# A change to a kernel

A Trainium2 kernel in raw Bass. Each change is traced through the code before it is run; then its result is given, and at the end why.

## The inputs

From the reference program:

~~~python
D_MODEL = 1024
BATCH = 1
SEQ = 1024
DEPTH = 1
HEAD_DIM = 64
FOX_HEADS = 8
DIL_GROUPS = ((128, 1), (512, 4), (2048, 16))
DIL_HEADS_PER_GROUP = 4
DIL_HEADS = DIL_HEADS_PER_GROUP * len(DIL_GROUPS)
D_FF = 4 * D_MODEL
ROPE_THETA = 500000.0
ROPE_DIM = HEAD_DIM // 4
Q_BLOCK = 128
EPS = 1e-6
NEG_INF = -1e30
FOX_W = FOX_HEADS * HEAD_DIM
DIL_W = DIL_HEADS * HEAD_DIM
DIL_OUT_W = DIL_HEADS_PER_GROUP * HEAD_DIM
IN_SPLIT_SIZES = (FOX_W, FOX_W, FOX_W, FOX_HEADS, DIL_W, DIL_W, DIL_W, D_MODEL, D_MODEL)
D_IN = sum(IN_SPLIT_SIZES)
kernel_name = 'hybrid_fox_dilated_gated_block'
_drawn_inputs = setup_inputs
def setup_inputs(seed: int = 0) -> dict:
    key = jax.random.key(seed)
    ks = jax.random.split(key, 12)
    f32 = jnp.float32
    def nrm(k, shape, fan_in):
        return jax.random.normal(k, shape, f32) * (fan_in ** -0.5)
    return {
        'x': jax.random.normal(ks[0], (BATCH, SEQ, D_MODEL), f32),
        'norm_attn_g': 1.0 + 0.02 * jax.random.normal(ks[1], (DEPTH, D_MODEL), f32),
        'w_in': nrm(ks[2], (DEPTH, D_MODEL, D_IN), D_MODEL),
        'b_forget': 2.0 + 0.5 * jax.random.normal(ks[3], (DEPTH, FOX_HEADS), f32),
        'w_branch_a': nrm(ks[4], (DEPTH, FOX_W, D_MODEL), FOX_W),
        'w_branch_b': nrm(ks[5], (DEPTH, DIL_OUT_W, D_MODEL), DIL_OUT_W),
        'w_out': nrm(ks[6], (DEPTH, D_MODEL, D_MODEL), D_MODEL),
        'norm_mlp_g': 1.0 + 0.02 * jax.random.normal(ks[7], (DEPTH, D_MODEL), f32),
        'w_up': nrm(ks[8], (DEPTH, D_MODEL, D_FF), D_MODEL),
        'w_down': nrm(ks[9], (DEPTH, D_FF, D_MODEL), D_FF),
        'norm_final_g': 1.0 + 0.02 * jax.random.normal(ks[10], (D_MODEL,), f32),
    }
def setup_inputs(seed=0):
    import zlib
    import numpy as np
    out = dict(_drawn_inputs(seed))
    spreads = {}
    factors = {'norm_attn_g': 6.822, 'norm_mlp_g': 8.932, 'norm_final_g': 8.483}
    for name, (base, spread) in spreads.items():
        noise = np.random.default_rng([zlib.crc32(name.encode()), seed]).standard_normal(out[name].shape)
        drawn = base * np.exp(spread * noise) if base else spread * noise
        out[name] = __import__('jax').numpy.asarray(drawn.astype(out[name].dtype))
    for name, factor in factors.items():
        out[name] = (out[name] * factor).astype(out[name].dtype)
    return out
~~~

## The kernel

This version passes the check below. Parts that the changes do not touch are left out, as marked.

~~~python
from contextlib import ExitStack
import concourse.bass as bass
from concourse import mybir
ALU = mybir.AluOpType
ACT = mybir.ActivationFunctionType
BF16 = mybir.dt.bfloat16
F32 = mybir.dt.float32
F32R = mybir.dt.float32r
AX_X = mybir.AxisListType.X
P = 128
D = 1024
S = 1024
KC = D // P
HD = 64
HALF = 512
EPS = 1e-6
BIG = 1e30
FOX_HEADS = 8
FOX_W = FOX_HEADS * HD
# ... lines 20 to 22 left out
COL_QB = COL_FA + FOX_HEADS
COL_KB = COL_QB + DIL_W
COL_VB = COL_KB + DIL_W
COL_GA = COL_VB + DIL_W
COL_GB = COL_GA + D
QSCALE = float(HD) ** -0.5
# ... lines 29 to 37 left out
STEPS = 16
BLOCKS = STEPS // 2
MIX = N_DIL + N_FOX
# ... lines 41 to 44 left out
def block_products(n):
# ... lines 46 to 50 left out
    elif n == UP + 1:
# ... lines 52 to 60 left out
PRODUCT = {x: i + 1 for i, x in enumerate(x for n in range(NB + 1) for x in block_products(n))}
# ... lines 62 to 65 left out
A_FORM = {x: i + 1 for i, x in enumerate(A_FORMS)}
# ... lines 67 to 69 left out
H_FORM = {x: i + 1 for i, x in enumerate(H_FORMS)}
Y_ORDER = (4, 5, 6, 7, 0, 1, 2, 3)
D_ORDER = (P1, P6, P2, P5, P7, P4, P3)
D_FORM = {(c, j): 7 * c + i + 1 for c in range(8) for i, j in enumerate(D_ORDER)}
FINAL = [x for n in range(NB - 4, NB + 1) for x in ((n - 1, "22"), (n - 1, "12"), (n - 1, "21"), (n, "11"))
         if NB - 4 <= x[0] < NB]
def final_events(n):
    return [i for i, (q, what) in enumerate(FINAL) if n == (q if what == "11" else q + 1)]
# ... lines 78 to 92 left out
def group_out(t, s):
    return next((g for g, steps in enumerate(group_steps(t)) if s - 1 in steps[-1:]), None)
# ... lines 95 to 133 left out
def group_half(ap, t, half):
    d = dil_of(t) or 1
    if d == 1:
        return ap[:, half * HALF:(half + 1) * HALF]
    n = HALF // d
# ... lines 139 to 142 left out
def build(nc, x, g_attn, w_in, b_forget, w_branch, w_out, g_mlp, w_up, w_down, g_final, rope, f_rows, r_rows, x_mid, hidden, out):
# ... lines 144 to 148 left out
    x_t = x.rearrange("(t p) d -> p t d", p=P)
    out_t = out.rearrange("(t p) d -> p t d", p=P)
    with ExitStack() as ctx:
# ... lines 152 to 158 left out
        hspl = at("hspl", [P, 2, KC, S], F32R, 0)
# ... lines 160 to 163 left out
        tmp = at("tmp", [P, 7, 1024], F32, 168)
        fbias = [at(f"fbias{i}", [P, 2, S], F32, 196 + 8 * i) for i in range(2)]
        q_fox = at("q_fox", [P, 2, 2, 2 * P], F32R, 192)
        pt_odd = at("pt_odd", [P, 2048], F32R, 128)
        up_b = [at(f"up_b{j}", [P, 2, 4, HALF], F32R, 64 + 16 * j) for j in range(3)]
        up_t2 = at("up_t2", [P, 2, 4, HALF], F32, 96)
        up_t13 = [at(f"up_t13_{k}", [P, 2, 2, HALF], F32R, 8 * k) for k in range(4)]
        up_t4b = at("up_t4b", [P, 2, 2, 4, HALF], F32R, 32)
        HI_KB = ((184, 192, 200), (154, 158, 162))
        LO_KB = ((188, 196, 206), (144, 180, 148))
        a_hi_t = [[at(f"a_hi{s}_{b}", [P, 2 + b // 2, HALF], F32R, HI_KB[s][b]) for b in range(3)] for s in range(2)]
        a_lo_t = [[at(f"a_lo{s}_{b}", [P, 2 + b // 2, HALF], F32R, LO_KB[s][b]) for b in range(3)] for s in range(2)]
        a_raw_t = [[at(f"a_raw{s}_{b}", [P, 2 + b // 2, HALF], F32, LO_KB[s][b]) for b in range(3)] for s in range(2)]
        spare = [at(f"spare{i}", [P, 3, HALF], F32, 168 + 6 * i) for i in range(2)]
        FORM_KB = (64, 80, 96, 0, 16, 32, 48)
        dn_b = [at(f"dn_b{j}", [P, 2, 2, 2, HALF], F32R, FORM_KB[j]) for j in range(7)]
        dn_raw = [at(f"dn_raw{j}", [P, 2, 2, 2, HALF], F32, FORM_KB[j]) for j in range(7)]
        f_sq = at("f_sq", [P, 4, HALF], F32, FORM_KB[P1])
# ... lines 182 to 189 left out
        spread_f = sb("spread_f", [P, 2, P], F32)
        spread = sb("spread", [P, 2, P], F32R)
# ... lines 192 to 196 left out
        xstat = sb("xstat", [P, KC], F32)
# ... lines 198 to 200 left out
        warm_c = sb("warm_c", [P, 1], F32)
        eps_c = sb("eps_c", [P, 1], F32)
        bfor = sb("bfor", [P, 1], F32)
        PS = [ctx.enter_context(nc.psum_tensor(f"ps{i}", [P, 1024], F32)) for i in range(4)]
# ... lines 205 to 210 left out
        def pt(B, part):
# ... lines 212 to 214 left out
            elif B % 2:
# ... lines 216 to 224 left out
        k_raw, v_raw = tmp[:, 4, :], tmp[:, 5, :]
        rope_c, rope_s = tmp[:, 0, :], tmp[:, 1, :]
        psc = [PS[0], PS[1]]
        def psp(u, g):
            return (PS[0] if u <= N_DIL and g % 2 else PS[3])[:, HALF:2 * HALF]
        pso = PS[3][:, 0:HALF]
        def o_bank(B):
            if B < BLOCKS * N_DIL:
                return PS[1][:, HALF:HALF + 2 * P] if B % 2 else pso[:, 0:2 * P]
            return pso[:, 0:2 * P]
        inv_bank = pso[0:STEPS, 2 * P:3 * P]
        def score_bias(G, n):
            t, s = divmod(G, STEPS)
            if t >= N_DIL:
                return fbias[t % 2][:, head_of(s), 0:n * P]
# ... lines 240 to 242 left out
        stat_nat = tmp[:, 1, 0:192].rearrange("p (w x c) -> p w x c", w=2, c=4)
        neg_nat, sum_nat = (tmp[:, 1, 96 * w:96 * w + 96].rearrange("p (g c) -> p g c", g=3) for w in range(2))
        mix_e = tmp[:, 1, 192:288].rearrange("p (g c) -> p g c", g=3)
        mix_r = tmp[:, 1, 288:384].rearrange("p (g c) -> p g c", g=3)
        top = tmp[:, 1, 384:416]
        lrow = [tmp[0:8, 0, :], tmp[0:8, 1, :], tmp[0:8, 3, :]]
        inv_wide = tmp[:, 5, :]
# ... lines 250 to 256 left out
        def q_raw(t):
            return tmp[:, 2 + t % 2, :]
        def probs(G):
            if G < STEPS * N_DIL:
                return tmp[:, 6, HALF + (G % 2) * 256:HALF + (G % 2 + 1) * 256]
            return tmp[:, G % 2, :]
# ... lines 263 to 266 left out
        gate0 = (tmp[:, 4, :], tmp[:, 2, :])
        def x_tile(i):
            return keep[:, i * 1024:(i + 1) * 1024]
        forget = [x_tile(i)[0:FOX_HEADS] for i in range(4, 8)]
        left, right = slice(0, HALF), slice(HALF, 2 * HALF)
        def ps_bank(i):
            return PS[i // 2][:, (i % 2) * HALF:(i % 2 + 1) * HALF]
# ... lines 274 to 281 left out
        def h_tile(k, e):
            return kp[:, k + 4 * e, :] if (k, e) != (3, 1) else tmp[:, 2, :]
        def form_place(j):
            return ((0, 0), (0, 1), (1, 0), (1, 1), (2, 0), (2, 1), (2, 2))[j]
        def a_part(n, j, part, k):
            b, i = form_place(j)
            cols = k * P if n < UP else k * 256 + n % 2 * P
            return (a_hi_t, a_lo_t)[part][form_of(n) % 2][b][:, i, cols:cols + P]
# ... lines 290 to 312 left out
        def to_natural(g, copy, eng):
# ... lines 314 to 318 left out
            copy(dst, src).then_inc(lt_out[g], 1)
        tile_in = [sem(f"tile_in{i}") for i in range(8)]
        small_in = sem("small_in")
# ... lines 322 to 327 left out
        w_used = sem("w_used")
        consts = sem("consts")
        spread_ok = sem("spread_ok")
        x_sq = sem("x_sq")
# ... lines 332 to 334 left out
        x_scaled = sem("x_scaled")
        xt_done = sem("xt_done")
        xhi = sem("xhi")
        xlo = sem("xlo")
        dchain = sem("dchain")
        achain = sem("achain")
        fz_ok = sem("fz_ok")
        fln_ok = sem("fln_ok")
# ... lines 343 to 449 left out
        def _(sp):
# ... lines 451 to 454 left out
            def load_bias(f):
                for h in range(2):
                    sp.dma_start(fbias[f % 2][:, h, :],
# ... lines 458 to 461 left out
                             inv_rows[0:STEPS, :]).then_inc(inv_stored, 16)
                sp.wait_ge(inv_stored, 16 * (f + 1))
                sp.wait_ge(vt_done, 2 * min(N_DIL + f + 2, MIX))
                for h in range(2):
                    sp.dma_start(inv_wide[h * HD:(h + 1) * HD, :],
                                 r_rows[2 * f + h:2 * f + h + 1, :].broadcast_to((HD, S))).then_inc(inv_in, 16)
            for i in range(4):
                sp.dma_start(x_tile(i), x_t[:, i, :]).then_inc(tile_in[i], 16)
            sp.dma_start(ga_g[:], g_attn).then_inc(small_in, 16)
# ... lines 471 to 479 stand in the diff
                t, j = {2: (MIX + 1, 0), 3: (MIX, 2), 4: (MIX + 1, 1)}.get(c - CH0 - 3 * MIX, (t, j))
                m = (t if t < N_DIL else t - N_DIL if t < MIX else t - MIX) * P
                cols = ((COL_KB, COL_QB, COL_VB) if t < N_DIL else (FOX_W, 0, 2 * FOX_W) if t < MIX
                        else (COL_GA, COL_GB, 0))
                src = w_br_v[:, :, m:m + P] if t >= MIX and j == 2 else w_in_v[:, :, cols[j] + m:cols[j] + m + P]
                if c == CH0 + 5:
                    sp.wait_ge(fcum_ok, 1)
                    sp.dma_start(f_rows, forget[2]).then_inc(fcum_out, 16)
                    sp.wait_ge(fcum_out, 16)
# ... lines 489 to 497 left out
                if t in (2, 4) and j == 2:
                    sp.wait_ge(roped, 16 * t)
                    sp.dma_start(tmp[:, 0:2, :], rope[:, t // 2, :, :]).then_inc(rope_in, 16)
# ... lines 501 to 503 left out
            def xcol(n):
                m = OUT_ORDER[n]
                sp.dma_start(tmp[:, 2 + n % 2, :].rearrange("p (t c) -> p t c", t=8),
                             x_t[:, :, m * P:m * P + P]).then_inc(xcol_in[n % 2], 16)
# ... lines 508 to 519 left out
            def load_form(c, j):
# ... lines 521 to 532 left out
                sp.dma_start(dn_raw[j][:, c % 2, 1, :, :],
                             hidden[2 * c:2 * c + 2, j].rearrange("k p c -> p k c")).then_inc(tile_in[j], 16)
# ... lines 535 to 583 left out
            for n in range(UP):
# ... lines 585 to 593 left out
                elif n == 1:
# ... lines 595 to 664 left out
            for n, i in enumerate(Y_ORDER):
# ... lines 666 to 669 left out
        def _(pool):
            n = [0]
            def step(ins):
                n[0] += 1
                ins.then_inc(consts, 1)
            def settle():
                pool.wait_ge(consts, n[0])
# ... lines 677 to 681 left out
            step(pool.memset(eps_c[:], EPS))
            step(pool.memset(spread_f[:], 0.0))
# ... lines 684 to 699 left out
            sv = spread_f[:].rearrange("p a (h d) -> p a h d", h=2)
# ... lines 701 to 704 left out
        N_CONST = 7 + 2 + 6 + 1 + 2
        @block.tensor
        def _(pe):
            def products_by_chunk(ps, w, mv, ready, n0):
                for k in range(KC):
                    pe.wait_ge(ready, n0 + k + 1)
                    for half in range(2):
                        cols = slice(half * HALF, (half + 1) * HALF)
                        for n, (wp, mp) in enumerate(((0, 0), (0, 1), (1, 0))):
                            ins = pe.matmul(ps[:, cols], w(wp, k), mv(mp, k)[:, cols], start=(k == 0 and n == 0),
                                            stop=(k == KC - 1 and n == 2), skip_group_check=True)
                return ins
            def split_products(ps, w, mv, ks):
                ins = None
                for half in range(2):
                    cols = slice(half * HALF, (half + 1) * HALF)
                    for k in range(ks):
                        for n, (wp, mp) in enumerate(((0, 0), (0, 1), (1, 0))):
                            ins = pe.matmul(ps[:, cols], w(wp, k), mv(mp, k)[:, cols],
                                            start=(k == 0 and n == 0), stop=(k == ks - 1 and n == 2))
                return ins
            def w_of(c):
                return lambda part, k: wsp[c % 2][:, part, k * P:(k + 1) * P]
# ... lines 728 to 753 stand in the diff
                if a == 0:
                    after(pe, raw_out, 6 * u + g - (1 if u <= N_DIL and g else 0))
                    pe.wait_ge(w_lo, c + 1)
                for n in range(a, b):
                    k, (wp, mp) = n // 3, ((0, 0), (0, 1), (1, 0))[n % 3]
                    ins = pe.matmul(psp(u, g), wsp[c % 2][:, wp, k * P:(k + 1) * P], hspl[:, mp, k, cols],
                                    start=(n == 0), stop=(n == 23), skip_group_check=True)
                if b == 24:
                    ins.then_inc(w_used if g % 2 else half_done, 1)
            def project_part(G, part):
                t, s = divmod(G, STEPS)
                if t < MIX:
                    for g, steps in enumerate(group_steps(t)):
                        if s in steps:
                            per = 24 // len(steps)
                            a = (s - steps[0]) * per
                            project(t + 1, g, a + per * part // 3, a + per * (part + 1) // 3)
            def scores(G):
                t, s = divmod(G, STEPS)
                h = head_of(s)
                tiles = tiles_of(G)
# ... lines 775 to 783 left out
                base = tiles[0][0]
                end = tiles[-1][0] + 1 - base
                for c0 in range(0, end, 4):
# ... lines 787 to 791 left out
                    for j, mask in tiles:
# ... lines 793 to 795 left out
                    for m, (lt, rh, oo) in enumerate(ops):
                        ins = pe.matmul(oo, lt, rh, start=(m == 0), stop=(m == len(ops) - 1), skip_group_check=True)
                ins.then_inc(qk_done, 1)
            def transposes(G):
# ... lines 800 to 802 left out
                for n, (a, b) in enumerate(units_of(G)):
                    u = units_before(G) + n
                    after(pe, pt_lo, u - 1)
                    for k in range(a, b):
                        ins = pe.transpose(PS[2][:, (u % 2) * HALF + (k - a) * P:(u % 2) * HALF + (k - a + 1) * P],
# ... lines 808 to 813 left out
            def values(B):
# ... lines 815 to 820 left out
                for n, (j, es) in enumerate(keys):
                    cols = slice(es[0] * P, (es[-1] + 1) * P)
                    for part in range(2):
                        moving = pt(B, part)[:, j - base, es[0]:es[-1] + 1, :].rearrange("p e c -> p (e c)")
                        ins = pe.matmul(o[:, cols], v_nat[:, j, 2 * (b % 2):2 * (b % 2) + 2, :].rearrange("p a d -> p (a d)"),
                                        moving, start=(part == 0 and (n == 0 or len(keys[0][1]) == 1)),
                                        stop=(part == 1 and n == len(keys) - 1), skip_group_check=True)
# ... lines 828 to 835 left out
            def mixer_steps(first, last):
                for G in range(first, last + 2):
# ... lines 838 to 840 left out
                        project_part(G, 0)
                    if first <= G - 1 < last:
                        transposes(G - 1)
                    if G < last:
                        project_part(G, 1)
                    if G < last:
                        project_part(G, 2)
                    if G % 2 and first <= G - 3 < last:
                        if G % STEPS == 1 and first:
                            inverse_rows(G // STEPS - N_DIL - 1)
# ... lines 851 to 857 stand in the diff
            project(N_DIL + 1, 0, 0, 8)
            pe.wait_ge(exp_done, STEPS * N_DIL)
            pe.wait_ge(pt_lo, STEPS * N_DIL)
            pe.wait_ge(on_done, BLOCKS * N_DIL)
            for g in range(3):
                for i in range(8):
                    ins = pe.transpose(PS[g][0:8, i * P:(i + 1) * P],
                                       dil_stat[:, 8 * g + i, :, :].rearrange("p w c -> p (w c)"), ident[:])
                ins.then_inc(lt_done, 1)
            project(N_DIL + 1, 0, 8, 16)
# ... lines 868 to 873 left out
            project(N_DIL + 1, 0, 16, 24)
            project(N_DIL + 1, 1, 0, 12)
# ... lines 876 to 881 left out
            project(N_DIL + 1, 1, 12, 24)
            pe.wait_ge(spread_ok, 1)
            for n in range(6):
                g, pair = divmod(n, 2)
                project(N_DIL + 1, 2, 4 * n, 4 * n + 4)
# ... lines 887 to 891 left out
                for half in range(2):
                    cols = slice(half * HALF, (half + 1) * HALF)
                    ins = pe.matmul(PS[n % 2][:, cols], spread[0:8, pair, :], alpha_st[:, g, cols], start=True, stop=True)
# ... lines 895 to 900 left out
            def branches(c):
                split_products(PS[2], w_of(c), lambda part, k: br_in[:, part, k, :], 4)
                split_products(PS[3], lambda part, k: wsp[c % 2][:, part, (4 + k) * P:(5 + k) * P],
                               lambda part, k: br_in[:, part, 4 + k, :], 2).then_inc(w_used, 1)
            C = CH0 + 3 * MIX
            pe.wait_ge(w_lo, C + 3)
            split_products(PS[0], w_of(C + 2), h_at, KC).then_inc(w_used, 1)
# ... lines 908 to 912 left out
            split_products(PS[1], w_of(C + 4), h_at, KC).then_inc(w_used, 1)
# ... lines 914 to 916 left out
            with pe.Fori(1, N_GATE // 2) as it:
                for n in range(6):
                    m, j = divmod(n, 3)
                    c = CH0 + 3 * MIX + n
                    if j < 2:
                        pe.wait_ge(sig_ok, it * 4 + 2 * m + PRIME)
                        pe.wait_ge(w_lo, it * 6 + (c + 1))
                        split_products(PS[j], w_of(c), h_at, KC).then_inc(w_used, 1)
# ... lines 925 to 928 left out
            def x_chunk(n):
# ... lines 930 to 934 left out
                for t in range(8):
                    ins = pe.transpose(PS[2 + n % 2][:, t * P:(t + 1) * P], tmp[:, 2 + n % 2, t * P:(t + 1) * P],
# ... lines 937 to 939 left out
            for n in range(KC):
# ... lines 941 to 946 left out
                if n == 0:
                    products_by_chunk(PS[0], w_of(c), h_at, m_lo, 0).then_inc(w_used, 1)
                    x_chunk(0)
                elif n < KC - 1:
                    split_products(PS[n % 2], w_of(c), h_at, KC).then_inc(w_used, 1)
                else:
                    for k in range(KC):
                        for half in range(2):
                            cols = slice(half * HALF, (half + 1) * HALF)
                            for i, (wp, mp) in enumerate(((0, 0), (0, 1), (1, 0))):
                                ins = pe.matmul(PS[n % 2][:, cols], w_of(c)(wp, k), h_at(mp, k)[:, cols],
                                                start=(k == 0 and i == 0), stop=(k == KC - 1 and i == 2),
                                                skip_group_check=True)
                        if k == KC - 1:
                            ins.then_inc(w_used, 1)
                        elif k % 2:
                            ins.then_inc(o_used, 1)
            def mean_square():
                pe.wait_ge(acc_ok, KC + 1)
                pe.wait_ge(xres, KC)
                for i in range(8):
                    ins = pe.matmul(PS[2][:, i:i + 1], tmp[:, 1, i * P:(i + 1) * P], mean_w[:, 0:1], start=True, stop=True)
# ... lines 969 to 981 left out
            def product(n, j):
# ... lines 983 to 991 left out
                elif j == P2 and n < 2:
                    pe.wait_ge(xres, KC)
                elif j in (P2, P6):
                    pe.wait_ge(s1_ok, n + 1)
                elif j == P5:
                    if n < 2:
                        pe.wait_ge(resid, KC)
                    elif n < 4:
                        pe.wait_ge(rstd_out, 1)
                    elif n < UP + 4:
                        pe.wait_ge(c12_ok, n - 3)
                elif j == P7:
                    pe.wait_ge(s2_ok, n + 1)
                elif j == P4:
# ... lines 1006 to 1017 left out
                for k in range(ks):
# ... lines 1019 to 1021 left out
                    for m, (wp, mp) in enumerate(((0, 0), (0, 1), (1, 0))):
                        ins = pe.matmul(o, a_part(n, j, wp, k), b_block(n, j, mp, k), start=(first and k == 0 and m == 0),
                                        stop=(k == ks - 1 and m == 2), skip_group_check=True)
# ... lines 1025 to 1039 left out
            for n, i in enumerate(Y_ORDER):
# ... lines 1041 to 1050 left out
        def _(act):
            act.sem_inc(sig_ok, 1)
            chain = [0]
            def link(ins):
                chain[0] += 1
                ins.then_inc(achain, 1)
                act.wait_ge(achain, chain[0])
            def split_hi(c, wait=0):
                act.wait_ge(w_in_s[c % 2], 16 * (c // 2 + 1))
                after(act, w_used, c - 1)
                act.copy(wsp[c % 2][:, 0, :], raw[c % 2][:, :]).then_inc(w_hi, 1)
# ... lines 1062 to 1068 stand in the diff
                               ACT.Sqrt).then_inc(x_root, 1)
            def x_hi(half, c):
                n = half * KC + c
                act.wait_ge(xt_done, n + 1)
# ... lines 1073 to 1103 stand in the diff
                else:
                    act.wait_ge(half_done, 3 * u + g // 2 + 1)
            def raw_evacuate(u, g):
                group_wait(u, g)
                if g == 0:
                    after(act, k_lo, 2 * u)
                elif g == 2:
                    after(act, q_lo, BLOCKS * (u - 1))
                elif g == 4:
                    after(act, vt_done, 2 * u)
                    after(act, norm_ok, u - 1 - N_DIL)
                    if u < N_DIL:
                        act.wait_ge(roped, 16 * u + 16)
                dst = k_raw if g < 2 else q_raw(u) if g < 4 else v_raw
# ... lines 1118 to 1123 stand in the diff
                    act.wait_ge(roped, 16 * u + 8)
                after(act, qk_done, STEPS * (u - 1))
                row = 64 * h
                act.copy(k_st[u % 2][h][row:row + 64], k_raw[row:row + 64]).then_inc(k_hi, 1)
            def query_hi(B, n):
                t, b = divmod(B, BLOCKS)
                if n == 0:
                    act.wait_ge(raw_out, 6 * t + 4)
                    if t < N_DIL:
                        act.wait_ge(roped, 16 * t + 16)
# ... lines 1134 to 1136 left out
                cols = slice(b // 2 * 2 * P, (b // 2 + 1) * 2 * P)
                act.activation(q_st(B)[dst:dst + 64, 0, :], q_raw(t)[row:row + 64, cols], ACT.Copy,
                               scale=-QSCALE).then_inc(q_hi, 1)
            def values_hi(t):
                for bank in range(2):
                    act.wait_ge(vt_done, 2 * t + bank + 1)
                    after(act, pv_done, BLOCKS * t)
                    act.copy(v_part[0][:, 4 * bank:4 * bank + 4, :, :],
                             PS[2][:, bank * HALF:(bank + 1) * HALF].rearrange("p (t h d) -> p t h d", t=4, h=2)
                             ).then_inc(v_hi, 1)
            def exps(G):
# ... lines 1148 to 1150 left out
                act.activation(probs(G)[:, 0:n * P], psc[G % 2][:, 0:n * P], ACT.Exp,
                               bias=stat(G, 0), scale=-1.0, accum_out=stat(G, 1)).then_inc(exp_done, 1)
            def probs_hi(G):
                if G // 2 == BLOCKS * N_DIL + 1:
                    act.wait_ge(comb_ok, 4)
                for n, (a, b) in enumerate(units_of(G)):
# ... lines 1157 to 1159 left out
                    act.copy(pt_tiles(G, 0, a, b),
                             PS[2][:, (u % 2) * HALF:(u % 2) * HALF + (b - a) * P].rearrange("p (j c) -> p j c", c=P)
                             ).then_inc(pt_hi, 1)
            def inverse_rows(f):
                act.wait_ge(pv_done, BLOCKS * (N_DIL + f + 1))
                after(act, inv_stored, 16 * f)
                act.copy(inv_rows[0:STEPS, :], inv_bank).then_inc(inv_out, 1)
            def out_part(B):
# ... lines 1168 to 1170 left out
                act.copy(o_part[row:row + 64, :], o_bank(B)[64 - row:P - row, :]).then_inc(op_done, 1)
            def mixer_steps(first, last):
                for G in range(first, last + 3):
                    t, s = divmod(G, STEPS)
                    if group_out(t, s) is not None and G < last:
                        raw_evacuate(t + 1, group_out(t, s))
                    if s == 0 and G > first:
                        raw_evacuate(t, 5 if t < MIX else 3)
# ... lines 1179 to 1188 left out
                    if G < last:
                        if s == 1:
                            values_hi(t)
                        if s == 2 and t != N_DIL:
                            split_hi(CH0 + 3 * t + 4)
                        if t == MIX - 1 and s == 9:
                            split_hi(CH0 + 3 * t + 5)
                        if t + 1 < MIX:
                            if s == (2 if t == N_DIL else 7):
                                split_hi(CH0 + 3 * t + 5)
                            if s in (8, 9):
# ... lines 1200 to 1206 stand in the diff
            k_stack(0, 0)
            k_stack(0, 1)
            raw_evacuate(0, 3)
            split_hi(4)
            raw_evacuate(0, 4)
            query_hi(0, 0)
            query_hi(0, 1)
            raw_evacuate(0, 5)
            mixer_steps(0, STEPS * N_DIL)
            to_natural(1, lambda dst, src: act.copy(dst, src), act)
            split_hi(CH0 + 3 * N_DIL + 4)
            act.wait_ge(lsub_ok, 1)
            act.activation(mix_e, mix_e, ACT.Exp).then_inc(lexp_ok, 1)
            raw_evacuate(N_DIL + 1, 0)
            act.wait_ge(alpha_f, 1)
            act.copy(alpha_nat[:, :, :, 0, :], mix_e.rearrange("p g (i h) -> p g i h", i=8)).then_inc(alpha_hi, 1)
            for g in (1, 2):
                act.wait_ge(at_done, 3)
                act.copy(alpha_st[:, g, :], PS[g][0:8, :]).then_inc(alpha_row[g], 1)
            raw_evacuate(N_DIL + 1, 1)
            raw_evacuate(N_DIL + 1, 2)
# ... lines 1228 to 1230 left out
            for k in BR_ORDER:
# ... lines 1232 to 1234 left out
                act.copy(br_in[:, 0, k, :], src).then_inc(br_hi, 1)
            C = CH0 + 3 * MIX
            split_hi(C + 3)
# ... lines 1238 to 1240 left out
            for n, gate in ((2, 0), (3, None), (4, 1), (5, None)):
                act.wait_ge(w_used, C + n + 1)
                if gate is not None:
                    act.activation(tmp[:, gate, :], PS[gate][:], ACT.Sigmoid).then_inc(sig_ok, 1)
                split_hi(C + n + 2)
            def gates(it, last):
                for n in range(6):
                    m, j = divmod(n, 3)
                    c = CH0 + 3 * MIX + n
                    if j < 2:
                        act.wait_ge(w_used, it * 6 + (c + 1))
                        act.wait_ge(mixed_ok, it * 2 + m + PRIME)
                        act.activation(tmp[:, j, :], PS[j][:], ACT.Sigmoid).then_inc(sig_ok, 1)
                    if last and n == 5:
                        for k in range(KC - 1):
                            act.wait_ge(mixed_ok, k + 1 + PRIME)
                            act.copy(hspl[:, 0, k, :], kp[:, k, :]).then_inc(m_hi, 1)
                    act.wait_ge(w_in_s[c % 2], it * 48 + 16 * ((c + 2) // 2 + 1))
                    act.wait_ge(w_used, it * 6 + (c + 1))
                    act.copy(wsp[c % 2][:, 0, :], raw[c % 2][:, :]).then_inc(w_hi, 1)
# ... lines 1261 to 1264 left out
            act.copy(hspl[:, 0, KC - 1, :], kp[:, KC - 1, :]).then_inc(m_hi, 1)
            def scale(n):
# ... lines 1267 to 1273 left out
                act.activation(h_tile(m % 4, m // 4), kp[:, m, :], ACT.Copy, scale=gm_g[:, m:m + 1]).then_inc(h_scaled, 1)
            def square_mid(n):
# ... lines 1276 to 1279 left out
                act.activation(tmp[:, 0, :], kp[:, m, :], ACT.Square).then_inc(sq_ok, 1)
            def h_hi(what, k):
                if what == "b11":
                    act.wait_ge(h_scaled, 2 * k + 1)
                    ins = act.copy(up_b[0][:, 0, k, :], h_tile(k, 0)[:, left])
                elif what == "b21":
                    act.wait_ge(h_scaled, 2 * k + 2)
                    ins = act.copy(up_b[1][:, 0, k, :], h_tile(k, 1)[:, left])
                elif what == "t2":
                    act.wait_ge(h_sum, 5 * k + 2)
                    ins = act.copy(up_b[2][:, 0, k, :], up_t2[:, 1, k, :])
                else:
# ... lines 1292 to 1295 left out
                    else:
                        act.wait_ge(w_used, CH_OUT + KC)
                    ins = act.copy(up_t4b[:, :, 0, k, :] if e else up_t13[k][:, 0, :, :],
                                   h_tile(k, e).rearrange("p (a c) -> p a c", a=2))
                ins.then_inc(hf_hi, 1)
            def form_hi(q, b):
# ... lines 1302 to 1307 left out
                elif q == 1:
                    act.wait_ge(w_used, CH_OUT + (KC - 1 if b == 0 else KC))
                src = third_raw(q) if b == 2 else a_raw_t[q % 2][b]
                act.copy(a_hi_t[q % 2][b][:], src[:]).then_inc(a_hi, 1)
            def copy_s1(q):
# ... lines 1313 to 1315 left out
                elif q <= UP:
# ... lines 1317 to 1319 left out
                act.copy(s1[q] if q < 2 else bank_b(q), bank_a(q)).then_inc(s1_ok, 1)
            def copy_s2(q):
# ... lines 1322 to 1324 left out
                elif q < UP:
                    act.wait_ge(c12_ok, q - 1)
                elif q == UP:
# ... lines 1328 to 1330 left out
                act.copy(s2[q % 2] if q < UP else bank_e(q), bank_a(q)).then_inc(s2_ok, 1)
            def copy_s3(q):
# ... lines 1333 to 1337 left out
                act.copy(s3, bank_a(q)).then_inc(s3_ok, 1)
            def square_hidden(u, ready, count, signal):
                act.wait_ge(ready, count)
                act.activation(u, u, ACT.Square).then_inc(signal, 1)
# ... lines 1342 to 1349 left out
            def dn_hi(c, j):
                act.wait_ge(tile_in[j], 16 * (c + 2))
                act.copy(dn_b[j][:, c % 2, 0, :, :], dn_raw[j][:, c % 2, 1, :, :]).then_inc(b_hi, 1)
            act.activation(warm_c[:], eps_c[:], ACT.Sqrt)
            for n in range(KC):
# ... lines 1355 to 1357 left out
                act.copy(kp[:, m, :], PS[2 + n % 2][:]).then_inc(xres, 1)
                if n >= 1:
                    scale(n - 1)
# ... lines 1361 to 1363 left out
                if n + 2 < KC:
                    split_hi(CH_OUT + n + 2)
# ... lines 1366 to 1374 left out
            scale(KC - 1)
# ... lines 1376 to 1382 left out
            act.activation(xstat[:], xstat[:], ACT.Sqrt).then_inc(mean_root, 1)
# ... lines 1384 to 1387 left out
            act.copy(kp[:, 3, :], PS[2][:]).then_inc(rstd_out, 1)
# ... lines 1389 to 1424 left out
            def final_square(i):
# ... lines 1426 to 1431 left out
                act.activation(f_sq[:, i % 4, :], dn_out(q, what), ACT.Square).then_inc(fsq, 1)
# ... lines 1433 to 1457 left out
            for part, cols in enumerate((slice(4, 8), slice(0, 4))):
                act.wait_ge(fmean_out, part + 1)
                act.activation(xstat[:, cols], xstat[:, cols], ACT.Sqrt).then_inc(froot, 1)
        @block.vector
        def _(dve):
# ... lines 1463 to 1465 left out
            def link(ins):
                chain[0] += 1
                ins.then_inc(dchain, 1)
                dve.wait_ge(dchain, chain[0])
            def split_lo(c, half=None):
                cols = slice(0, 1024) if half is None else slice(half * HALF, (half + 1) * HALF)
                dve.wait_ge(w_hi, c + 1)
                ins = dve.tensor_tensor(wsp[c % 2][:, 1, cols], raw[c % 2][:, cols],
                                        wsp[c % 2][:, 0, cols].bitcast(F32), ALU.subtract)
                if half != 0:
                    ins.then_inc(w_lo, 1)
            for half in range(2):
                h4 = slice(4 * half, 4 * half + 4)
                dve.wait_ge(x_sq, 4 * half + 4)
                dve.tensor_scalar(xstat[:, h4], xstat[:, h4], 1.0 / D, EPS, ALU.mult, ALU.add).then_inc(x_st, 1)
                dve.wait_ge(x_root, half + 1)
                dve.reciprocal(xrstd[:, h4], xstat[:, h4]).then_inc(x_rs, 1)
                dve.wait_ge(x_rs, half + 1)
                for i in range(4):
                    t = 4 * half + i
# ... lines 1486 to 1494 stand in the diff
                    cols = slice(half * HALF, (half + 1) * HALF)
                    dve.scalar_tensor_tensor(out=hspl[:, 1, c, cols], in0=bank, scalar=ga_g[:, c:c + 1],
                                             in1=hspl[:, 0, c, cols].bitcast(F32), op0=ALU.mult,
                                             op1=ALU.subtract).then_inc(xlo, 1)
            H8 = FOX_HEADS
            fz, fe, fc, fo = forget
            dve.wait_ge(w_used, 1)
            dve.wait_ge(xt_done, 16)
            dve.wait_ge(small_in, 48)
            dve.tensor_scalar(fz, PS[2][0:H8, :], bfor[0:H8, :], None, ALU.add).then_inc(fz_ok, 1)
            split_lo(2)
            link(dve.memset(fo, 1.0))
            dve.wait_ge(fln_ok, 1)
            dve.wait_ge(fz_ok, 1)
            link(dve.scalar_tensor_tensor(out=fz, in0=fz, scalar=0.0, in1=fe, op0=ALU.min, op1=ALU.subtract))
            dve.tensor_tensor_scan(fc, fo, fz, 0.0, ALU.mult, ALU.add).then_inc(fcum_ok, 1)
            dve.wait_ge(consts, N_CONST)
            def rotate(u, which, half, n):
# ... lines 1513 to 1521 left out
                else:
# ... lines 1523 to 1525 left out
                    elif n == 2:
# ... lines 1527 to 1535 left out
            def query_lo(B):
                t, b = divmod(B, BLOCKS)
                row = 64 * (b % 2)
                cols = slice(b // 2 * 2 * P, (b // 2 + 1) * 2 * P)
                dve.wait_ge(q_hi, 2 * B + 1)
                dve.scalar_tensor_tensor(out=q_st(B)[row:row + 64, 1, :], in0=q_raw(t)[row:row + 64, cols], scalar=-QSCALE,
                                         in1=q_st(B)[row:row + 64, 0, :].bitcast(F32),
                                         op0=ALU.mult, op1=ALU.subtract).then_inc(q_lo, 1)
            def values_lo(t):
                for bank in range(2):
                    dve.wait_ge(v_hi, 2 * t + bank + 1)
                    dve.tensor_tensor(v_part[1][:, 4 * bank:4 * bank + 4, :, :],
                                      PS[2][:, bank * HALF:(bank + 1) * HALF].rearrange("p (t h d) -> p t h d", t=4, h=2),
                                      v_part[0][:, 4 * bank:4 * bank + 4, :, :].bitcast(F32),
# ... lines 1550 to 1559 left out
            def probs_lo(G):
                for n, (a, b) in enumerate(units_of(G)):
                    u = units_before(G) + n
                    dve.wait_ge(pt_hi, u + 1)
                    dve.tensor_tensor(pt_tiles(G, 1, a, b),
                                      PS[2][:, (u % 2) * HALF:(u % 2) * HALF + (b - a) * P].rearrange("p (j c) -> p j c", c=P),
                                      pt_tiles(G, 0, a, b).bitcast(F32), ALU.subtract).then_inc(pt_lo, 1)
            def inverses(f):
                dve.wait_ge(exp_done, STEPS * (N_DIL + f + 1))
                cols = slice(f * STEPS, (f + 1) * STEPS)
                dve.reciprocal(rowinv[:, cols], fox_stat[:, 1, cols]).then_inc(inv_done, 1)
# ... lines 1571 to 1590 left out
            def side_work(G):
# ... lines 1592 to 1594 left out
                if t == MIX - 1 and s == 10:
                    jobs += [lambda: split_lo(CH0 + 3 * t + 5, 0), lambda: split_lo(CH0 + 3 * t + 5, 1)]
                first = t == N_DIL
                for s0, s1, c in ((-1, -1, 3 * t + 4) if first else (3, 4, 3 * t + 4),
                                  (3, 3, 3 * t + 5) if first else (8, 8, 3 * t + 5), (14, 14, 3 * t + 6)):
                    if u < MIX or c == 3 * t + 4:
                        jobs += [lambda c=c: split_lo(CH0 + c, 0)] if s == s0 else []
                        jobs += [lambda c=c: split_lo(CH0 + c, 1)] if s == s1 else []
# ... lines 1603 to 1633 left out
            split_lo(3)
# ... lines 1635 to 1638 left out
            split_lo(4)
# ... lines 1640 to 1643 left out
            split_lo(CH0 + 3 * N_DIL + 4)
            dve.wait_ge(ln_done, 1)
            dve.memset(q_fox[0:64, 1, 1, :].bitcast(F32), 0.0)
            link(dve.tensor_copy(stat_nat, pso[:, 0:192].rearrange("p (x w c) -> p w x c", w=2, c=4)))
            link(dve.tensor_tensor(top, neg_nat[:, 0, :], neg_nat[:, 1, :], ALU.min))
            link(dve.tensor_tensor(top, top, neg_nat[:, 2, :], ALU.min))
# ... lines 1650 to 1653 left out
            link(dve.tensor_tensor(mix_r, mix_e, sum_nat, ALU.mult))
            link(dve.tensor_tensor(top, mix_r[:, 0, :], mix_r[:, 1, :], ALU.add))
            link(dve.tensor_tensor(top, top, mix_r[:, 2, :], ALU.add))
            link(dve.reciprocal(top, top))
# ... lines 1658 to 1673 left out
            for n, k in enumerate(BR_ORDER):
# ... lines 1675 to 1680 left out
            split_lo(C + 3)
            for n in range(2, 6):
                if n in (3, 5):
                    m = n // 4
                    pair = (gate0, (tmp[:, 0, :], tmp[:, 1, :]))[m]
                    dve.wait_ge(w_used, C + n + 1)
# ... lines 1687 to 1691 left out
                split_lo(C + n + 2)
            def mixed_lo(c):
                dve.wait_ge(m_hi, c + 1)
                dve.tensor_tensor(hspl[:, 1, c, :], kp[:, c, :], hspl[:, 0, c, :].bitcast(F32), ALU.subtract).then_inc(m_lo, 1)
            def gates(it, last):
                for n in range(6):
# ... lines 1698 to 1702 left out
                    if j == 2:
                        dve.wait_ge(w_used, it * 6 + (c + 1))
                        for a in range(2):
                            dve.wait_ge(sig_ok, it * 4 + (2 * m + a + 1) + PRIME)
                            dve.tensor_tensor(tmp[:, a, :], tmp[:, a, :], PS[2 + a][:], ALU.mult).then_inc(gmul, 1)
                        dve.wait_ge(gmul, it * 4 + (2 * m + 2) + PRIME)
                        a0 = it * 2048 + m * 1024
                        dve.tensor_tensor(keep[:, a0:a0 + 1024] if last else keep[:, bass.ds(a0, 1024)], tmp[:, 0, :], tmp[:, 1, :],
# ... lines 1711 to 1720 left out
            def sums(q, ops=(1, 2, 3, 4)):
                a = {x: a_block(q, x) for x in ("a11", "a12", "a21", "a22", "s1", "s2", "s3", "s4")}
                for i in ops:
                    if i == 1:
# ... lines 1725 to 1727 left out
                        elif q == 1:
                            dve.wait_ge(xct_done, KC)
                        ins = add(a["s1"], a["a21"], a["a22"])
                    elif i == 2:
                        dve.wait_ge(a_sum, 4 * q + 1)
                        ins = add(a["s3"], a["a11"], a["a21"], ALU.subtract)
                    elif i == 3:
                        ins = add(a["s2"], a["s1"], a["a11"], ALU.subtract)
                    else:
                        dve.wait_ge(a_sum, 4 * q + 3)
                        if q == 1:
                            dve.wait_ge(w_used, CH_OUT + KC - 1)
                        elif q == 2:
                            dve.wait_ge(mean_done, 1)
                        elif q == 3:
                            dve.wait_ge(hf_lo, H_FORM["t4b", 3])
                        elif q >= 4:
# ... lines 1745 to 1772 left out
            def h_lo(what, k):
# ... lines 1774 to 1776 left out
                elif what == "b21":
                    out, src = up_b[1], h_tile(k, 1)[:, left]
                elif what == "t2":
# ... lines 1780 to 1789 left out
            def add_square(n):
                dve.wait_ge(sq_ok, n + 1)
                dve.wait_ge(acc_ok, n + 1)
                add(tmp[:, 1, :], tmp[:, 1, :], tmp[:, 0, :]).then_inc(acc_ok, 1)
            def residual(n):
                m = OUT_ORDER[n]
                dve.wait_ge(w_used, CH_OUT + n + 1)
                dve.wait_ge(xres, n + 1)
                add(kp[:, m, :], kp[:, m, :], PS[n % 2][:]).then_inc(resid, 1)
            dve.memset(tmp[:, 1, :], 0.0).then_inc(acc_ok, 1)
            for n in range(KC - 1):
# ... lines 1801 to 1815 left out
                if n + 2 < KC:
                    split_lo(CH_OUT + n + 2)
# ... lines 1818 to 1834 left out
            dve.tensor_scalar(xstat[:], PS[2][:, 0:8], EPS, None, ALU.add).then_inc(mean_eps, 1)
            form_lo(1, 1)
            dve.wait_ge(mean_root, 1)
            dve.reciprocal(xrstd[:], xstat[:]).then_inc(rstd_ok, 1)
            for k in range(4):
                h_lo("t4b", k)
            def up_r11(q):
# ... lines 1842 to 1845 left out
                elif q >= 2:
# ... lines 1847 to 1885 left out
            def t_sums(q, ops=(1, 2, 3, 4)):
                for i in ops:
# ... lines 1888 to 1892 left out
                    elif i == 2:
# ... lines 1894 to 1897 left out
                    elif i == 3:
# ... lines 1899 to 1909 left out
            def dn_add(n, what):
                j, bank, signal = {"11": (P2, bank_b, c11_ok), "12": (P3, bank_e, c12_ok), "21": (P4, bank_a, c21_ok),
# ... lines 1912 to 1916 left out
                add(o, o, bank(n)).then_inc(signal, 1)
# ... lines 1918 to 1925 left out
            def final_sum(i):
                half = int(FINAL[i][1][1]) - 1
                cols = (left, right)[half]
                dve.wait_ge(fsq, i + 1)
                if i == 0:
                    dve.wait_ge(gfin_in, 16)
                    link(dve.memset(f_acc[:], 0.0))
                else:
                    dve.wait_ge(facc, i)
                add(f_acc[:, cols], f_acc[:, cols], f_sq[:, i % 4, :]).then_inc(facc, 1)
# ... lines 1936 to 2031 left out
            for part, tiles in enumerate(((4, 5), (6, 7, 0, 1, 2, 3))):
                cols = (slice(4, 8), slice(0, 4))[part]
                dve.wait_ge(fmean, part + 1)
                dve.tensor_scalar(xstat[:, cols], ps_bank(4 + part)[:, cols], EPS, None, ALU.add).then_inc(fmean_out, 1)
                dve.wait_ge(froot, part + 1)
                dve.reciprocal(xrstd[:, cols], xstat[:, cols]).then_inc(frstd, 1)
# ... lines 2038 to 2048 left out
    half = HD // 8
# ... lines 2050 to 2082 left out
~~~

## The check

Each version is built for the chip and then run in the instruction-level simulator with its race detector on. The run must end, and the outputs must be finite and agree with the reference within bounds. A version can fail by a data race, a semaphore race, a deadlock, NaN or inf, wrong values, a read of memory that it has not written, or a refusal by the build. The simulator fills memory that was never written with NaN and refuses most reads of bytes that still belong to an earlier tile. The race detector takes semaphore waits and drains, with what follows from them, as order. Queue order serves between TensorE's matmuls and transposes, except in the row-tile case below; on another engine it does not order a compute instruction's write after an earlier compute instruction's read, whatever the distance. It also counts as data races, when nothing orders them, two engines on one PSUM bank and 32-partition quadrant, reads included; two matmuls from different row tiles of one tiling mode into one bank and quadrant; and two Pool instructions in which different Q7 cores both read or both write the same 16 partitions, the cores being counted from each operand's start partition. A wait on an engine's compute instruction covers its earlier compute instructions. Most reads of SBUF or PSUM bytes last written under another tensor's name are refused, padding included.

## Change 1, to the kernel above

~~~diff
--- before.py
+++ after.py
@@ -471,9 +471,11 @@
             sp.dma_start(gm_g[:], g_mlp).then_inc(small_in, 16)
             sp.dma_start(bfor[0:FOX_HEADS, :], b_forget).then_inc(small_in, 16)
             load_chunk(0, w_in_v[:, :, COL_FA:COL_FA + P])
-            for i in range(4, 8):
+            for i in range(4, 6):
                 sp.dma_start(x_tile(i), x_t[:, i, :]).then_inc(tile_in[i], 16)
             load_chunk(1, w_in_v[:, :, COL_KB:COL_KB + P])
+            for i in range(6, 8):
+                sp.dma_start(x_tile(i), x_t[:, i, :]).then_inc(tile_in[i], 16)
             sp.dma_start(tmp[:, 0:2, :], rope[:, 0, :, :]).then_inc(rope_in, 16)
             for c in range(2, CH_OUT):
                 t, j = divmod(c - CH0, 3)
@@ -728,26 +730,32 @@
             def h_at(part, k):
                 return hspl[:, part, k, :]
             pe.wait_ge(consts, N_CONST)
-            for half in range(2):
-                for c in range(KC):
-                    n = half * KC + c
-                    if c == 0:
-                        pe.wait_ge(x_scaled, 4 * half + 4)
-                    if n >= 4:
-                        pe.wait_ge(xlo, n - 3)
-                    bank = PS[(n % 4) // 2][:, (n % 2) * HALF:(n % 2 + 1) * HALF]
-                    for t in range(4):
+            def x_transposes(half, chunks, tiles):
+                for c in chunks:
+                    bank = PS[c % 4 // 2][:, (c % 2) * HALF:(c % 2 + 1) * HALF]
+                    for t in tiles:
                         ins = pe.transpose(bank[:, t * P:(t + 1) * P], x_tile(4 * half + t)[:, c * P:(c + 1) * P], ident[:])
-                    ins.then_inc(xt_done, 1)
+                    if tiles[-1] == 3:
+                        ins.then_inc(xt_done, 1)
+            def forget_products(half, k):
                 cols = slice(half * HALF, (half + 1) * HALF)
+                pe.wait_ge(xlo, 8 * half + k + 1)
+                for n, (wp, mp) in enumerate(((0, 0), (0, 1), (1, 0))):
+                    ins = pe.matmul(PS[2][:, cols], w_of(0)(wp, k), hspl[:, mp, k, cols],
+                                    start=(k == 0 and n == 0), stop=(k == KC - 1 and n == 2), skip_group_check=True)
+                return ins
+            def forget_half(half):
+                for t in range(4):
+                    pe.wait_ge(x_scaled, 4 * half + t + 1)
+                    x_transposes(half, range(4), [t])
                 if half == 0:
                     pe.wait_ge(w_lo, 1)
-                for k in range(KC):
-                    pe.wait_ge(xlo, 8 * half + k + 1)
-                    for n, (wp, mp) in enumerate(((0, 0), (0, 1), (1, 0))):
-                        ins = pe.matmul(PS[2][:, cols], w_of(0)(wp, k), hspl[:, mp, k, cols],
-                                        start=(k == 0 and n == 0), stop=(k == KC - 1 and n == 2))
-            ins.then_inc(w_used, 1)
+                for k in range(4):
+                    forget_products(half, k)
+                    x_transposes(half, [4 + k], range(4))
+                for k in range(4, KC):
+                    ins = forget_products(half, k)
+                return ins
             def project(u, g, a, b):
                 c = CH0 + 3 * u + g // 2
                 cols = slice((g % 2) * HALF, (g % 2 + 1) * HALF)
@@ -851,7 +859,10 @@
                         values((G - 3) // 2)
                     if G % STEPS == 1 and G < last:
                         value_transposes(G // STEPS)
-            for g in range(6):
+            forget_half(0)
+            project(0, 0, 0, 24)
+            forget_half(1).then_inc(w_used, 1)
+            for g in range(1, 6):
                 project(0, g, 0, 24)
             pe.wait_ge(fz_ok, 1)
             mixer_steps(0, STEPS * N_DIL)
@@ -1062,7 +1073,7 @@
             def square(i):
                 act.wait_ge(tile_in[i], 16)
                 after(act, x_sq, i)
-                act.activation(PS[3][:], x_tile(i), ACT.Square, accum_out=xstat[:, i:i + 1]).then_inc(x_sq, 1)
+                act.activation(fbias[0][:, 0, :], x_tile(i), ACT.Square, accum_out=xstat[:, i:i + 1]).then_inc(x_sq, 1)
             def root(half):
                 act.wait_ge(x_st, half + 1)
                 act.activation(xstat[:, 4 * half:4 * half + 4], xstat[:, 4 * half:4 * half + 4],
@@ -1073,31 +1084,6 @@
                 bank = PS[(n % 4) // 2][:, (n % 2) * HALF:(n % 2 + 1) * HALF]
                 act.activation(hspl[:, 0, c, half * HALF:(half + 1) * HALF], bank, ACT.Copy,
                                scale=ga_g[:, c:c + 1]).then_inc(xhi, 1)
-            for i in range(4):
-                square(i)
-            root(0)
-            square(4)
-            split_hi(0)
-            act.wait_ge(small_in, 48)
-            for c in range(4):
-                x_hi(0, c)
-            square(5)
-            for c in range(4, KC):
-                x_hi(0, c)
-            square(6)
-            square(7)
-            root(1)
-            split_hi(1)
-            for c in range(KC):
-                x_hi(1, c)
-            act.wait_ge(consts, N_CONST)
-            act.copy(spread[:], spread_f[:]).then_inc(spread_ok, 1)
-            split_hi(2)
-            act.wait_ge(fz_ok, 1)
-            fz, fe = forget[:2]
-            link(act.activation(fe, fz, ACT.Abs))
-            link(act.activation(fe, fe, ACT.Exp, scale=-1.0))
-            act.activation(fe, fe, ACT.Ln, bias=1.0).then_inc(fln_ok, 1)
             def group_wait(u, g):
                 if g % 2:
                     act.wait_ge(w_used, CH0 + 3 * u + g // 2 + 1)
@@ -1118,6 +1104,35 @@
                 d = dil_of(u) or 1
                 act.copy(group_half(dst, u, g % 2), psp(u, g).rearrange("p (l r) -> p r l", r=d) if d > 1 else psp(u, g)
                          ).then_inc(raw_out, 1)
+            act.wait_ge(consts, 6)
+            act.activation(warm_c[:], eps_c[:], ACT.Sqrt)
+            for i in range(4):
+                square(i)
+            root(0)
+            square(4)
+            split_hi(0)
+            act.wait_ge(small_in, 48)
+            for c in range(KC):
+                x_hi(0, c)
+                if c == 1:
+                    square(5)
+                elif c == 3:
+                    split_hi(1)
+                elif c == 5:
+                    square(6)
+            square(7)
+            root(1)
+            for c in range(KC):
+                x_hi(1, c)
+            act.wait_ge(consts, N_CONST)
+            act.copy(spread[:], spread_f[:]).then_inc(spread_ok, 1)
+            raw_evacuate(0, 0)
+            split_hi(2)
+            act.wait_ge(fz_ok, 1)
+            fz, fe = forget[:2]
+            link(act.activation(fe, fz, ACT.Abs))
+            link(act.activation(fe, fe, ACT.Exp, scale=-1.0))
+            act.activation(fe, fe, ACT.Ln, bias=1.0).then_inc(fln_ok, 1)
             def k_stack(u, h):
                 act.wait_ge(raw_out, 6 * u + 2)
                 if u < N_DIL:
@@ -1200,7 +1215,6 @@
                                 k_stack(t + 1, s - 8)
                             if s == 13:
                                 split_hi(CH0 + 3 * t + 6)
-            raw_evacuate(0, 0)
             raw_evacuate(0, 1)
             split_hi(3)
             raw_evacuate(0, 2)
@@ -1486,9 +1500,9 @@
                     dve.tensor_scalar(x_tile(t), x_tile(t), xrstd[:, t:t + 1], None, ALU.mult).then_inc(x_scaled, 1)
                 if half == 0:
                     split_lo(0)
-                else:
-                    split_lo(1)
                 for c in range(KC):
+                    if (half, c) == (0, 4):
+                        split_lo(1)
                     n = half * KC + c
                     dve.wait_ge(xhi, n + 1)
                     bank = PS[(n % 4) // 2][:, (n % 2) * HALF:(n % 2 + 1) * HALF]
~~~

### Trace

1. The hunks in diff order.
- SP: `x_tile(6)` and `x_tile(7)` now load after `load_chunk(1, ...)`. Touches `tile_in[6..7]` and `w_in_s[1]`.
- PE: the x transposes and forget products become `x_transposes`, `forget_products`, `forget_half`. Touches PS[0], PS[1] (four banks), PS[2], `xt_done`, `xlo`, `x_scaled`, `w_lo`, `hspl`.
- PE: `project(0, 0, 0, 24)` goes between the two halves; `forget_half(1)` carries `w_used`.
- ACT: `square` writes `fbias[0][:, 0, :]` in place of `PS[3][:]`.
- ACT: the opening block moves below `raw_evacuate`. It gains a `consts` wait of 6 and a `warm_c` activation; `split_hi(1)`, `square(5)`, `square(6)` move; `raw_evacuate(0, 0)` moves up before `split_hi(2)`.
- DVE: `split_lo(1)` moves from half 1 to before c = 4 of half 0.

2. SP. Each x tile has its own `tile_in[i]`, so order among them changes no count. `load_chunk(1)` keeps its place among the chunks. The body of `load_chunk` is left out. `square(6)` needs tile 6, queued behind chunk 1; raw slot 1 has no earlier user, so the chunk needs nothing from ACT's later work on any printed line.

3. Transpose counts. In half 0 the first pass calls `x_transposes(0, range(4), [t])` for t = 0..3. Only `[3]` satisfies `tiles[-1] == 3`, so chunks 0..3 increment `xt_done` to 1..4, in chunk order. Then each call `x_transposes(half, [4 + k], range(4))` has `tiles[-1]` equal to 3 and increments once: 5..8. Half 1 gives 9..16. `x_hi` waits `n + 1` with n = 8·half + c, the same numbering. The increment on tile 3's transpose covers the earlier tiles, since matmuls complete in program order.

4. Do the banks agree? PE uses `PS[c % 4 // 2]` and column half `c % 2`; ACT and DVE use n % 4 and n % 2 with n = 8·half + c. 8 is a multiple of 4, so c = 5 in half 1 (n = 13) is bank 1 on both sides.

5. Bank reuse, with the old `pe.wait_ge(xlo, n - 3)` gone. Chunk 4 (bank 0) follows `forget_products(0, 0)`, which waits `xlo` 1: DVE has finished reading bank 0, and DVE had waited `xhi` 1, so ACT has too. Chunk 7 follows the wait for `xlo` 4. Half 1 chunks 0..3 follow `forget_products(0, 7)`, which waited `xlo` 8, so all four banks are free. Chunk 4 of half 1 follows `xlo` 9. The removed wait is replaced at every reuse.

6. Does spreading tile by tile harm PSUM contents? Each transpose may clear the bank's written bits, but the PSUM page of the Trainium skill says bits, not data, are cleared, and nothing accumulates in these banks. The forget accumulation sits in PS[2], one bank per half, with `start` only at k = 0, n = 0. Transposes between its products go to other banks. Its matmuls now carry `skip_group_check=True`.

7. `x_scaled`: waits 1..4 and 5..8, one per tile. DVE scales in order t = 4·half + i, each with an increment, so value t + 1 covers tile t. The first transposes also have `consts` N_CONST for `ident`.

8. `project(0, 0)`: c = CH0, chunk 1. It waits `w_lo` 2; `after(pe, raw_out, 0)` asks nothing. It reads `hspl[:, mp, k, 0:512]` for all k, already final because PE waited `xlo` 8. Output is PS[3] right. Square no longer writes PS[3], so no ACT access precedes it there. It increments `half_done`, not `w_used`. Thus `w_used` remains 1 for forget and 2 for `project(0, 1)`.

9. Later groups. g = 1 writes PS[0] right (bank 1). Its last readers are n = 13, and PE waited `xlo` 16. g = 2 writes PS[3] right after waiting `raw_out` 2 − 1 = 1, which is `raw_evacuate(0, 0)`. That read of PS[3] is finished before the write, so no collision. Group 1 is still evacuated second by the line left in place, so `raw_out` order is kept.

10. Could ACT and DVE wedge? ACT: squares 0..3; `root(0)` needs `x_st` 1 from DVE after `x_sq` 4. Then square 4, `split_hi(0)`, x_hi 0..3 with xt_done 1..4, which need only scaled tiles. `split_hi(1)` follows c = 3: `after(act, w_used, 0)` asks nothing. x_hi(0, 4) needs xt_done 5, so PE needs `w_lo` 1 and `xlo` 1. DVE has done `split_lo(0)` after `w_hi` 1, then xlo 1..4, then `split_lo(1)` needing `w_hi` 2, which ACT issues before x_hi(0, 4). DVE therefore moves on to xlo 5. No cycle.

11. Second half. ACT issues `square(7)` and `root(1)` after x_hi(0, 7); DVE reaches half 1 after xlo 8, sees `x_sq` 8, and returns `x_st` 2. PE passes `project(0, 0)` with `w_lo` 2 and waits for x_scaled 5..8, which DVE gives. ACT's `raw_evacuate(0, 0)` waits `half_done` 1, already issued by PE before forget_half(1). `split_hi(2)` waits `w_used` 1, from forget_half(1), whose inputs ACT supplied before. `fz_ok` needs `w_used` 1 and `xt_done` 16. All ordered forward.

12. Does fz overwrite x tiles still being read? `forget` is x_tile(4..7); DVE waits `xt_done` 16, which covers every transpose. The fz read of PS[2] follows `w_used` 1, and PE waits `fz_ok` before the mixer uses PS[2].

13. `act.wait_ge(consts, 6)`. Is eps_c among the first six? Five source lines (677 to 681) lie between `settle` and `step(pool.memset(eps_c[:], EPS))`; `spread_f` follows. N_CONST opens with 7, which fits five steps plus eps_c as sixth and spread_f as seventh. The five lines are left out, so this is an inference from that constant. All increments come from Pool in order. Sqrt of 1e-6 is finite. The later second write of `warm_c` follows ACT's own `x_sq` waits, which cover the first write.

14. `fbias[0][:, 0, :]` occupies 196 to 200 KB, shape [P, 1024] F32, equal to x_tile's. Consecutive squares are ordered by `after(act, x_sq, i)`. Printed neighbours: `tmp` ends at 196, `q_fox` is 192 to 196, the a_* tensors come later. Nobody reads the squares. The next writer is `load_bias`, which follows `f_rows`, stored after `fcum_ok`; that follows `xt_done` 16 and so the squares. The load's exact place, and any other tensor at 196 KB in lines 152 to 163, are left out.

15. `raw_evacuate(0, 0)` writes `k_raw`, `tmp[:, 4, :]`; the rope DMA fills only `tmp[:, 0:2]`. `after(act, k_lo, 0)` asks nothing. No overlap.

16. Forecast: no fault follows from the printed lines. The riskiest access is the reuse of the four transpose banks without the old wait, closed by `pe.wait_ge(xlo, 8 * half + k + 1)`. What remains is unseen: the count to eps_c, and who else lives at 196 KB early.

Verdict before the run: it passes the check (chance of passing: 85 in 100).

### Result

The version passed the check. It also gave the right result on a Trainium2 chip.

## Why change 1 passed

A near version failed with a data race:

~~~text
RaceCondition: Single-core race (core 0)
WRITE(tmp_56) without proper synchronization with prior op WRITE(q_fox_59) which is Pool instruction #13, but this WRITE is only synchronized with Pool instructions through #10.
Prior Instruction I-1080 :  PL Memset out=[dt.float32@q_fox_59_set+256:[[1024, 128], [1, 256]]] mode=Const constant=0  update:S[consts]++1
Current Instruction I-10130 : ACT Activation wait:S[tile_in0]>=16 out=[dt.float32@tmp_56_set+6144:[[7168, 128], [1, 1024]], dt.float32@xstat_set:[[8, 128], [1, 1]]] in=[dt.float32@keep_51_set:[[8192, 128], [1, 1024]], 0, 1, 0] func=ActivationFunctionType.Square  update:S[x_sq]++1
~~~

From that version to this one:

~~~diff
--- before.py
+++ after.py
@@ -1074,5 +1074,5 @@
                 act.wait_ge(tile_in[i], 16)
                 after(act, x_sq, i)
-                act.activation(tmp[:, 6, :], x_tile(i), ACT.Square, accum_out=xstat[:, i:i + 1]).then_inc(x_sq, 1)
+                act.activation(fbias[0][:, 0, :], x_tile(i), ACT.Square, accum_out=xstat[:, i:i + 1]).then_inc(x_sq, 1)
             def root(half):
                 act.wait_ge(x_st, half + 1)
~~~

The easiest place to break is the scratch output of `square`. `PS[3]` can no longer serve, because `project(0, 0, 0, 24)` now runs before `forget_half(1)`, and its matmuls write the right half of `PS[3]` with no wait on `square(7)`, which ACT issues after `x_hi(0, 7)` (that mix was not run). The change moves the scratch to SBUF, where its bytes need to have no unordered writer.

The near version chose `tmp[:, 6, :]`. `tmp` starts at 168 KB with 4 KB per plane, so plane 6 is 192 to 196 KB, exactly the bytes of `q_fox`. The message names the pair: I-1080, a Pool Memset of `q_fox_59`, and I-10130, the first Square, writing `tmp_56` at element 6144 = 6 × 1024. That Memset is Pool instruction #13. ACT's order reaches only #10; the only consts wait printed ahead of the squares is `act.wait_ge(consts, 6)`, and `act.wait_ge(consts, N_CONST)` comes after them. `tile_in0` orders only the tile's load.

The passing line writes `fbias[0][:, 0, :]`, 196 to 200 KB, beside `q_fox` and not over it. The rule is the checker's, shown in the message: two engines' writes to the same bytes need a semaphore order, whatever the tensor names. The kernel before the change wrote `PS[3][:]`, which no Pool memset of `q_fox` can meet.

The trace in hindsight. The forecast was right. Step 14 decided it: it placed `fbias[0][:, 0, :]` at 196 to 200 KB and `q_fox` at 192 to 196, so the two do not overlap. It did not say that Pool zeroes `q_fox` early; that line is left out and the message shows it.

Steps 13 and 14 rested partly on left-out lines: the position of `eps_c` among the consts, and other users of 196 KB. The pass shows no unordered access there under the checker. Step 8 rightly noted that the squares no longer write `PS[3]`, which `project(0, 0)` writes.

To carry over. When a throwaway output moves to another buffer, compute its byte range and check every tensor placed on those bytes, start-up memsets included, against the waits that precede the first write. A wait on part of a constants count does not cover the later memsets.
